# A change to a kernel

A Trainium2 kernel in Tile for eight cores. Each change is traced through the code before it is run; then its result is given, and at the end why.

## The inputs

From the reference program:

~~~python
D_MODEL = 1024
BATCH = 1
SEQ = 2048
DEPTH = 1
D_MIX = D_MODEL
D_CONV = D_MIX // 2
CONV_GROUPS = 8
CONV_WIDTH = 3
D_DELTA = D_MIX - D_CONV
DN_HEADS = 4
DN_HEAD_DIM = D_DELTA // DN_HEADS
DN_CONV_WIDTH = 4
DN_CHUNK = 64
N_GROUPS = 4
EXPERTS_PER_GROUP = 8
N_EXPERTS = N_GROUPS * EXPERTS_PER_GROUP
TOP_K = 2
D_EXPERT = D_MODEL // 4
MOE_BLOCK = 128
LN_EPS = 1e-5
RMS_EPS = 1e-6
DEEP_ALPHA = (2 * DEPTH) ** 0.25
DEEP_BETA = (8 * DEPTH) ** -0.25
IN_SPLITS = [D_CONV, D_CONV, D_CONV, 3 * D_DELTA, D_DELTA, DN_HEADS, DN_HEADS]
D_IN = sum(IN_SPLITS)
kernel_name = "hymba_conv_gdn_hiermoe_deepnorm_adaln"
_drawn_inputs = setup_float32
def setup_float32(seed: int = 0) -> dict:
    key = jax.random.key(0)
    ks = jax.random.split(key, 24)
    f32 = jnp.float32
    nrm = lambda k, shape, s: jax.random.normal(k, shape, f32) * s
    dt = jnp.exp(jax.random.uniform(ks[10], (DEPTH, DN_HEADS), f32, math.log(1e-3), math.log(1e-1)))
    return {
        "x": nrm(ks[0], (BATCH, SEQ, D_MODEL), 1.0),
        "c": nrm(ks[1], (BATCH, D_MODEL), 1.0),
        "w_ada": nrm(ks[2], (DEPTH, D_MODEL, 6 * D_MODEL), D_MODEL ** -0.5),
        "b_ada": nrm(ks[3], (DEPTH, 6 * D_MODEL), 0.01),
        "w_in": nrm(ks[4], (DEPTH, D_MODEL, D_IN), D_MODEL ** -0.5),
        "conv_w": nrm(ks[5], (DEPTH, CONV_WIDTH, D_CONV), CONV_WIDTH ** -0.5),
        "conv_norm_w": 1.0 + nrm(ks[6], (DEPTH, D_CONV), 0.01),
        "dn_conv_w": nrm(ks[7], (DEPTH, DN_CONV_WIDTH, 3 * D_DELTA), DN_CONV_WIDTH ** -0.5),
        "dn_A_log": jnp.log(jax.random.uniform(ks[8], (DEPTH, DN_HEADS), f32, 1.0, 16.0)),
        "dn_dt_bias": dt + jnp.log(-jnp.expm1(-dt)),
        "dn_norm_w": 1.0 + nrm(ks[9], (DEPTH, DN_HEAD_DIM), 0.01),
        "w_out": nrm(ks[11], (DEPTH, D_MIX, D_MODEL), D_MIX ** -0.5 * DEEP_BETA),
        "ln1_g": 1.0 + nrm(ks[12], (DEPTH, D_MODEL), 0.01),
        "ln1_b": nrm(ks[13], (DEPTH, D_MODEL), 0.01),
        "w_grp": nrm(ks[14], (DEPTH, D_MODEL, N_GROUPS), D_MODEL ** -0.5),
        "b_grp": nrm(ks[15], (DEPTH, N_GROUPS), 0.01),
        "w_exp": nrm(ks[16], (DEPTH, D_MODEL, N_EXPERTS), D_MODEL ** -0.5),
        "b_exp": nrm(ks[17], (DEPTH, N_EXPERTS), 0.01),
        "w_gate": nrm(ks[18], (DEPTH, N_EXPERTS, D_MODEL, D_EXPERT), D_MODEL ** -0.5),
        "w_up": nrm(ks[19], (DEPTH, N_EXPERTS, D_MODEL, D_EXPERT), D_MODEL ** -0.5),
        "w_down": nrm(ks[20], (DEPTH, N_EXPERTS, D_EXPERT, D_MODEL), D_EXPERT ** -0.5 * DEEP_BETA),
        "ln2_g": 1.0 + nrm(ks[21], (DEPTH, D_MODEL), 0.01),
        "ln2_b": nrm(ks[22], (DEPTH, D_MODEL), 0.01),
    }
def setup_float32(seed=0):
    import zlib
    import numpy as np
    out = dict(_drawn_inputs(seed))
    spreads = {}
    factors = {'b_ada': 3.171,
     'conv_norm_w': 8.0,
     'dn_norm_w': 8.0,
     'ln1_g': 3.837,
     'ln1_b': 3.66,
     'b_grp': 33.462,
     'b_exp': 8.0,
     'ln2_g': 30.684,
     'ln2_b': 31.103}
    for name, (base, spread) in spreads.items():
        noise = np.random.default_rng([zlib.crc32(name.encode()), seed]).standard_normal(out[name].shape)
        drawn = base * np.exp(spread * noise) if base else spread * noise
        out[name] = __import__('jax').numpy.asarray(drawn.astype(out[name].dtype))
    for name, factor in factors.items():
        out[name] = (out[name] * factor).astype(out[name].dtype)
    return out
def setup_inputs():
    return {k: jnp.asarray(v).astype(jnp.bfloat16) for k, v in setup_float32(0).items()}
~~~

## The kernel

This version passes the check below. Parts that the changes do not touch are left out, as marked.

~~~python
from contextlib import ExitStack
import numpy as np
from concourse import mybir
import concourse.bass as bass
from concourse.libnrt import CoreAddress, get_dma_mask_from_physical, logical_to_physical_core_id
F32, F16, BF, FR = mybir.dt.float32, mybir.dt.float16, mybir.dt.bfloat16, mybir.dt.float32r
ALU, ACT = mybir.AluOpType, mybir.ActivationFunctionType
G8 = [list(range(8))]
CAP = 48
ALPHA = 2.0 ** 0.25
LN_EPS, RMS_EPS = 1e-5, 1e-6
def input_shard_spec():
    return {}
def const_tables():
    i = np.arange(128)[:, None]
    j = np.arange(128)[None, :]
    t = [(i == j), (i <= j)]
    for lv in range(7):
        b = 1 << lv
        t.append(-1.0 * ((i // (2 * b) == j // (2 * b)) & ((i // b) % 2 == 1) & ((j // b) % 2 == 0)))
    t.append((i // 64 == j // 64) / 64.0)
    t.append((0 * i + j + 1)[:, :CAP])
    t.append(0 * i + 0 * j + 1.0)
    return np.concatenate([np.asarray(a, np.float32) for a in t], axis=1)
def kernel(tc, ins, outs):
# ... lines 26 to 31 left out
    V, S, G, T = nc.vector, nc.scalar, nc.gpsimd, nc.tensor
    def mm(o, l, r, start=True, stop=True):
        return T.matmul(o, l, r, start=start, stop=stop)
    def rsqrt(o, i, eps, tmp, scale=1.0):
        S.activation(tmp, i, ACT.Ln, bias=eps, scale=scale)
        S.activation(o, tmp, ACT.Exp, scale=-0.5)
    def after(i, j):
        tc.add_manual_dep(i.ins, j.ins.name, mybir.DependencyInfo(mybir.DependencyClass.NoSync, mybir.DependencyReason.DATA), reason="order")
    def silu(o, p, th, pc):
        V.tensor_scalar(pc, p, -40.0, None, ALU.max)
        first = S.activation(th, pc, ACT.Exp, scale=-1.0)
        S.activation(th, th, ACT.Ln, bias=1.0)
        S.activation(th, th, ACT.Exp, scale=-1.0)
        V.tensor_tensor(o, th, pc, ALU.mult)
        return first
    top = ExitStack()
    with top:
        per = top.enter_context(tc.sbuf_pool(name="persist", bufs=1))
        S.preload_act_table_set("natural_log_exp_and_others")
        epst = per.tile([128, 3], F32, name="epst")
# ... lines 52 to 54 left out
        K16 = per.tile([128, 11 * 128 + CAP], F16, name="K16")
        K32 = per.tile([128, 256], F32, name="K32")
# ... lines 57 to 59 left out
        identb = per.tile([128, 128], BF, name="identb")
        ones32 = per.tile([128, 128], F32, name="ones32")
        onesb = per.tile([128, 128], FR, name="onesb")
        modT = per.tile([128, 8, 6], F32, name="modT")
        modT48 = modT[:].rearrange("p r i -> p (r i)")
        prm = per.tile([128, 128], F32, name="prm")
        prmB = per.tile([128, 37], F32, name="prmB")
        xt = per.tile([128, 2, 1024], BF, name="xt")
        wo16 = per.tile([128, 8, 1024], F16, name="wo16", tag="wo16")
        wt = [per.tile([128, 6144], BF, name=f"wt{g}", tag=f"wt{g}") for g in range(4)]
        wr = per.tile([128, 8, 36], BF, name="wr")
        yT = per.tile([128, 8, 256], F16, name="yT")
        psp = top.enter_context(tc.psum_pool(name="ps", bufs=1))
        pmx = []
        with tc.manual_schedule(engines={mybir.EngineType.SP, mybir.EngineType.PE, mybir.EngineType.Pool}), tc.sbuf_pool(name="ph1", bufs=1) as p1, tc.sbuf_pool(name="wk", bufs=2) as wk:
            cnt = [0, 0, 5]
            def ps(dt=F32, n=512):
                cnt[0] += 1
                if cnt[0] % cnt[2] == 4:
                    return psp.tile([128, n], dt, name="ps", tag="pq3", bufs=1)
                return psp.tile([128, n], dt, name="ps", tag="ps", bufs=4)
            def pf(dt=F32, n=512):
                cnt[1] += 1
                return psp.tile([128, n], dt, name="pf", tag=f"pq{cnt[1] % 3}", bufs=1)
            prow = p1.tile([128, 128], BF, name="prow")
            prowB = p1.tile([37, 128], BF, name="prowB")
            crow = p1.tile([8, 128], BF, name="crow")
            browA = p1.tile([2, 128], BF, name="browA")
            browB = p1.tile([4, 128], BF, name="browB")
            wadaA = p1.tile([128, 8, 256], BF, name="wadaA", tag="hT")
            wadaB = p1.tile([128, 8, 512], BF, name="wadaB", tag="vkuw")
            xh = p1.tile([3, 1024], BF, name="xh", tag="Lm")
            wz = p1.tile([128, 8, 520], BF, name="wz")
            alog = p1.tile([128, 2, 4], BF, name="alog")
            hm = p1.tile([128, 1], F32, name="hm")
            wiv = ins["w_in"][0].rearrange("(k p) n -> p k n", p=128)
            def wcol(col):
                if col >= 3072:
                    return wz, col - 3072
                g = (2, 3, 0, 1)[col // 768]
                return wt[g][:].rearrange("p (k n) -> p k n", k=8), col % 768
            def load_win(a, b):
                t, o = wcol(a)
                nc.sync.dma_start(out=t[:, :, o:o + b - a], in_=wiv[:, :, a:b])
# ... lines 104 to 125 left out
            cc16 = p1.tile([128, 8, 2], F16, name="cc16")
            cT, cl = cc16[:, :, 0], cc16[:, :, 1]
            cs = p1.tile([128, 2, 8], F32, name="cs")
# ... lines 129 to 132 left out
            def ada_cols(p, wada, brow, n, o):
                for i in range(n):
                    for kk in range(8):
                        mm(p[:, 3 * i:3 * i + 2], wada[:, kk, i * 128:(i + 1) * 128], cc16[:, kk, :], kk == 0, kk == 7)
                    mm(p[:, 3 * i + 2:3 * i + 3], brow[:], identb[0:n, i:i + 1])
                V.reduce_sum(o, p[:, 0:3 * n].rearrange("p (i t) -> p i t", t=3), axis=mybir.AxisListType.X)
            mymod = p1.tile([128, 6], F32, name="mymod")
            modA = per.tile([128, 8, 2], F32, name="modA")
            modB = per.tile([128, 8, 4], F32, name="modB")
# ... lines 142 to 148 left out
            gate = p1.tile([1, 4], F32, name="gate")
# ... lines 150 to 168 left out
            brb = p1.tile([1, 36], BF, name="brb")
# ... lines 170 to 177 left out
            diagc = p1.tile([128, 12, 128], BF, name="diagc")
            dgq, dgk, dgv = [p1.tile([128, 16, 128], BF, name=n, tag=n) for n in ("dgq", "dgk", "dgv")]
            def build(eng, d, col):
                if eng == 0:
                    G.tensor_scalar_mul(d, identb[:], prm[:, col:col + 1])
                elif eng == 1:
                    V.tensor_scalar(d, identb[:], prm[:, col:col + 1], None, ALU.mult)
                else:
                    S.activation(d, identb[:], ACT.Copy, scale=prm[:, col:col + 1])
            def builds(*ds):
                for d, m0, engs in ds:
                    for m in range(4):
                        for t in range(4):
                            build(engs[t % 2], d[:, t * 4 + m, :], 12 + t * 12 + m0 + m)
# ... lines 192 to 196 left out
            hT = p1.tile([128, 8, 260], F16, name="hT", tag="hT")
            s1p = p1.tile([128, 8], F32, name="s1p")
# ... lines 199 to 209 left out
            hh = p1.tile([128, 8, 4], F32, name="hh")
# ... lines 211 to 214 left out
            for k in range(8):
                src = px[k // 4][:, (k % 4) * 256:(k % 4) * 256 + 256]
                if k >= 4:
                    S.activation(hT[:, k, 4:260], src, ACT.Identity, bias=modT48[:, k:k + 1], scale=s1p[:, k:k + 1])
                else:
                    V.tensor_scalar(hT[:, k, 4:260], src, s1p[:, k:k + 1], modT48[:, k:k + 1], ALU.mult, ALU.add)
            front.close()
            def inproj(o, col):
                w, q = wcol(col)
                for k in range(8):
                    mm(o, w[:, k, q:q + 128], hT[:, k, 1:260], k == 0, k == 7)
            ba = p1.tile([128, 2, 8], F32, name="ba")
            def ba_mm():
                pba = ps()
                for c in range(2):
                    for k in range(8):
                        mm(pba[:, c * 8:c * 8 + 8], hT[:, k, 4 + c * 128:132 + c * 128], wz[:, k, 512:520], k == 0, k == 7)
                V.tensor_copy(ba[:], pba[:, 0:16].rearrange("p (c e) -> p c e", c=2))
            def sc(name, dt=F32):
                return p1.tile([128, 2, 4], dt, name=name)
            aexp = p1.tile([128, 4], F32, name="aexp")
            sa, sb_, sg, beta, gc, ge, egc, eend, ekend, scw = [sc(n) for n in ("sa", "sb_", "sg", "beta", "gc", "ge", "egc", "eend", "ekend", "scw")]
            eIe = p1.tile([128, 8], F32, name="eIe")
            lnb, ngc = sc("lnb"), sc("ngc")
            dtb = p1.tile([128, 4], F32, name="dtb")
            dec16 = p1.tile([128, 4, 2, 128], F16, name="dec16", tag="dec16")
            decT16 = p1.tile([128, 4, 2, 128], F16, name="decT16")
            erow = p1.tile([128, 4, 256], F16, name="erow")
# ... lines 243 to 272 left out
            def decay_rows(hp):
                pr = ps()
                for h2 in range(2):
                    for c in range(2):
                        mm(pr[:, (h2 * 2 + c) * 128:(h2 * 2 + c + 1) * 128], sg[:, c, hp * 2 + h2:hp * 2 + h2 + 1].to_broadcast([128, 128]), triu32)
                return pr
            def decays(hp):
                pr = decay_rows(hp)
                dec = wk.tile([128, 2, 2, 128], F32, name="dec", tag="th", bufs=5)
                for h2 in range(2):
                    for c in range(2):
                        V.tensor_scalar(dec[:, h2, c], pr[:, (h2 * 2 + c) * 128:(h2 * 2 + c + 1) * 128], gc[:, c, hp * 2 + h2:hp * 2 + h2 + 1], 0.0, ALU.subtract, ALU.max)
                for h2 in range(2):
                    for c in range(2):
                        S.activation(dec16[:, hp * 2 + h2, c], dec[:, h2, c], ACT.Exp, scale=-1.0, bias=lnb[:, c, hp * 2 + h2:hp * 2 + h2 + 1])
            def decays_t(hp):
                pr = decay_rows(hp)
                decT = wk.tile([128, 2, 2, 128], F32, name="decT", tag="th", bufs=5)
                for h2 in range(2):
                    for c in range(2):
                        V.tensor_scalar(decT[:, h2, c], pr[:, (h2 * 2 + c) * 128:(h2 * 2 + c + 1) * 128], gc[:, c, hp * 2 + h2:hp * 2 + h2 + 1], 0.0, ALU.subtract, ALU.min)
                sl = slice(hp * 2, hp * 2 + 2)
                S.activation(erow[:, sl].rearrange("p h t -> p (h t)"), pr[:], ACT.Exp)
                S.activation(decT16[:, sl], decT[:], ACT.Exp)
                G.tensor_tensor(decT16[:, sl].rearrange("p h c t -> p (h c) t"), decT16[:, sl].rearrange("p h c t -> p (h c) t"),
                                triu.unsqueeze(1).to_broadcast([128, 4, 128]), ALU.mult)
            raws = {}
            def proj(col0, hp, halves=(0, 1)):
                if 0 in halves:
                    raws[col0, hp] = wk.tile([128, 2, 260], F16, name="raw", bufs=4)
                raw = raws[col0, hp]
                for i in halves:
                    p = ps()
                    inproj(p[:, 0:259], col0 + (hp * 2 + i) * 128)
                    S.copy(raw[:, i, 1:260], p[:, 0:259])
            later = []
            def taps(col0, dg, dst, hp, defer=False):
                raw = raws[col0, hp]
                pcv = ps()
                for i in range(2):
                    m = hp * 2 + i
                    for tap in range(4):
                        mm(pcv[:, i * 256:i * 256 + 256], dg[:, tap * 4 + m, :], raw[:, i, 1 + tap:257 + tap], tap == 0, tap == 3)
                th = wk.tile([128, 512], F32, name="th", tag="th", bufs=5)
                pc = wk.tile([128, 512], F32, name="pc", tag="th", bufs=5)
                later.append(lambda: silu(dst[:, hp * 2:hp * 2 + 2].rearrange("p h t -> p (h t)"), pcv[:], th[:], pc[:]))
                if not defer:
                    later.pop()()
            qT = p1.tile([128, 4, 256], F16, name="qT")
            kT = p1.tile([128, 4, 256], F16, name="kT")
            vT = p1.tile([128, 4, 256], F16, name="vT")
            sqs = {}
            def l2sq(dst, hp):
                f = dst[:, hp * 2:hp * 2 + 2].rearrange("p h t -> p (h t)")
                sq = wk.tile([128, 512], FR, name="sq")
                V.tensor_tensor(sq[:], f, f, ALU.mult)
                sqs[hp] = sq
            def l2n(dst, hp, cst):
                f = dst[:, hp * 2:hp * 2 + 2].rearrange("p h t -> p (h t)")
                p = ps()
                mm(p[:], onesb[:], sqs[hp][:])
                rs = wk.tile([128, 512], F32, name="rs", tag="th", bufs=5)
                lt = wk.tile([128, 512], F32, name="lt", tag="th", bufs=5)
                rsqrt(rs[:], p[:], epst[:, 0:1], lt[:])
                V.scalar_tensor_tensor(f, f, cst, rs[:], ALU.mult, ALU.mult)
            Lm = p1.tile([128, 4, 2, 128], F16, name="Lm", tag="Lm")
            def kk(hp):
                p = ps()
                for i in range(4):
                    h, c = hp * 2 + i // 2, i % 2
                    kk_ = kT[:, h, c * 128:c * 128 + 128]
                    mm(p[:, i * 128:i * 128 + 128], kk_, kk_)
                V.tensor_tensor(flat(Lm, hp), p[:], flat(dec16, hp), ALU.mult)
            def flat(t, hp):
                return t[:, hp * 2:hp * 2 + 2].rearrange("p h c t -> p (h c t)")
            def u3(t, hp):
                return t[:, hp * 2:hp * 2 + 2].rearrange("p h c t -> p (h c) t")
            vkuw = p1.tile([128, 2, 8, 256], F16, name="vkuw", tag="vkuw")
            vkb, uw = vkuw[:, 0], vkuw[:, 1]
            ke = p1.tile([128, 8, 128], F16, name="ke")
            qkT = p1.tile([128, 8, 128], F16, name="qkT")
            def prep_vk(hp):
                pv, pk = ps(F16, 1024), ps(F16, 1024)
                for p, src in ((pk, kT), (pv, vT)):
                    for i in range(4):
                        h, c = hp * 2 + i // 2, i % 2
                        T.transpose(p[:, i * 128:i * 128 + 128], src[:, h, c * 128:c * 128 + 128], ident)
                for i in range(4):
                    h, c = hp * 2 + i // 2, i % 2
                    S.activation(vkb[:, hp * 4 + i, 0:128], pv[:, i * 128:i * 128 + 128], ACT.Copy, scale=beta[:, c, h:h + 1])
                k4 = pk[:, 0:512].rearrange("p (h c t) -> p h c t", h=2, c=2)
                for o, g in ((vkb[:, hp * 4:hp * 4 + 4, 128:256], scw), (ke[:, hp * 4:hp * 4 + 4, :], ekend)):
                    V.tensor_tensor(o.rearrange("p (h c) t -> p h c t", c=2), k4, g[:, :, hp * 2:hp * 2 + 2].rearrange("p c h -> p h c").unsqueeze(3).to_broadcast([128, 2, 2, 128]), ALU.mult)
            def prep_qk(hp):
                p = ps()
                for i in range(4):
                    h, c = hp * 2 + i // 2, i % 2
                    mm(p[:, i * 128:i * 128 + 128], kT[:, h, c * 128:c * 128 + 128], qT[:, h, c * 128:c * 128 + 128])
                V.tensor_tensor(qkT[:, hp * 4:hp * 4 + 4].rearrange("p a b -> p (a b)"), p[:], flat(decT16, hp), ALU.mult)
            wexp = [None] * 4
            zz = p1.tile([128, 4, 256], F32, name="zz")
            G2, B2 = per.tile([128, 8], F32, name="G2"), per.tile([128, 8], F32, name="B2")
            wrg = per.tile([128, 8, 36], F32, name="wrg")
            rbias = per.tile([36, 1], F32, name="rbias")
            def ginproj(o, col):
                w, q = wcol(col)
                for k in range(8):
                    mm(o, w[:, k, q:q + 128], hT[:, k, 1:260], k == 0, k == 7)
                    if k % 4 == 3:
                        yield
            def load_expert(j):
                wexp[j] = per.tile([128, 6144], BF, name=f"wexp{j}", tag=f"wt{j}")
                for w, nm in enumerate(("w_gate", "w_up", "w_down")):
                    nc.sync.dma_start(out=wexp[j][:, w * 2048:w * 2048 + 2048].rearrange("p (k n) -> p k n", k=2 if w == 2 else 8),
                                      in_=ins[nm][0, bass.ds(pid * 4 + j, 1)].rearrange("o (k p) n -> p (o k) n", p=128))
            y1s = {}
            def zblock(m):
                pz = pf()
                yield from ginproj(pz[:, 0:259], 3072 + m * 128)
                th = wk.tile([128, 512], F32, name="thz")
                silu(zz[:, m, :], pz[:, 3:259], th[:, 0:256], th[:, 256:512])
            def modB_send():
                ppB = pf()
                mm(ppB[:, 0:37], prowB[:], identb[0:37, 0:37])
                V.tensor_copy(prmB[:], ppB[:, 0:37])
                ada_cols(pf(), wadaB, browB, 4, mymod[:, 2:6])
                with tc.collective(replica_groups=G8, shared_outs=[modB[:]], sems=1) as cc:
                    inc = cc.remote_dma_broadcast_einops(modB[:], mymod[:, 2:6], remote_sem=cc.sems[0], repeat="R p f -> S p R f")
                    cc.wait_inc(cc.sems[0], inc, acquire=[modB[:]])
            g1r = p1.tile([128, 1024], F32, name="g1r")
            blkb = p1.tile([128, 128], FR, name="blkb")
            wr32 = p1.tile([128, 8, 36], F32, name="wr32")
            def modB_use():
                V.tensor_copy(modT48[:, 16:48], mB)
                g1v = per.tile([128, 8], F32, name="g1v")
                V.tensor_scalar_mul(g1v[:], modT48[:, 16:24], 1.0 / ALPHA)
                g1h = per.tile([128, 2, 8], F16, name="g1h")
# ... lines 410 to 419 left out
                s2p = per.tile([128, 8], F32, name="s2p")
# ... lines 421 to 425 left out
            def fold(k):
                w_out = wk.tile([128, 1024], BF, name="w_out")
                nc.sync.dma_start(out=w_out[:], in_=ins["w_out"][0, k * 128:k * 128 + 128])
                G.tensor_tensor(wo16[:, k], w_out[:], g1r[:], ALU.mult)
            def router_w():
                V.tensor_copy(wr32[:], wr[:])
                V.tensor_tensor(wrg[:], wr32[:], G2[:].unsqueeze(2).to_broadcast([128, 8, 36]), ALU.mult)
                br32 = p1.tile([1, 36], F32, name="br32")
                V.tensor_copy(br32[:], brb[:])
                pb = pf()
                for k in range(8):
                    mm(pb[0:36, 0:1], wr32[:, k], B2[:, k:k + 1], k == 0, False)
                mm(pb[0:36, 0:1], br32[:], ones32[0:1, 0:1], False, True)
                V.tensor_copy(rbias[:], pb[0:36, 0:1])
            def convblock(m):
                i = m % 2
                if i == 0:
                    y1s[m // 2] = wk.tile([128, 2, 256], F32, name="y1")
# ... lines 444 to 446 left out
                csb = wk.tile([128, 260], F32, name="csb")
                S.copy(csb[:, 1:260], pC[:, 0:259])
                yield from ginproj(pU[:, 0:259], 1024 + m * 128)
                tcu = wk.tile([128, 260], F16, name="tcu")
# ... lines 451 to 453 left out
                bsb = wk.tile([128, 256], F32, name="bsb")
# ... lines 455 to 460 left out
            def convnorm(mp):
                y1 = y1s[mp]
                sq = wk.tile([128, 512], FR, name="sqc", tag="thz")
# ... lines 464 to 467 left out
                rs = wk.tile([128, 512], F32, name="rsc", tag="thz")
                lt = wk.tile([128, 512], F32, name="ltc", tag="thz")
# ... lines 470 to 473 left out
            def outproj_conv():
                cnt[2] = 1
                pmx.extend(psp.tile([128, 512], F32, name=f"pq{i}", tag=f"pq{i}", bufs=1) for i in range(4))
# ... lines 477 to 489 left out
                def with_folds(units):
                    for _ in units:
                        k = next(ks, None)
                        if k is not None:
                            fold(k)
                        yield
# ... lines 496 to 509 left out
            def fill(n):
                for _ in range(n):
                    next(fl, None)
# ... lines 513 to 534 left out
            QS = 128.0 ** -0.5
# ... lines 536 to 555 left out
            def mask_l(lv):
                for hp in range(2):
                    Lb = wk.tile([128, 4, 128], F16, name="Lb", bufs=8)
                    mk = K16[:, (2 + lv) * 128:(3 + lv) * 128].unsqueeze(1).to_broadcast([128, 4, 128])
                    eng = V if lv < 2 else G
                    eng.tensor_tensor(Lb[:], u3(Lm, hp), mk, ALU.mult)
                    Lbs[lv, hp] = Lb
            for lv in range(3):
                mask_l(lv)
            for lv in range(7):
# ... lines 566 to 568 left out
                if lv == 3:
                    Ie = p1.tile([128, 4, 2, 128], F16, name="Ie", tag="dec16")
# ... lines 571 to 573 left out
                for hp in range(2):
                    Lb = Lbs[lv, hp]
                    pz = ps()
                    for i in range(4):
                        mm(pz[:, i * 128:i * 128 + 128], Lb[:, i], ident if lv == 0 else Uc[hp][:, i])
                    if lv == 0:
                        Un = wk.tile([128, 4, 128], F16, name=f"U{hp}", bufs=2)
                        Tn = wk.tile([128, 4, 128], F16, name=f"T{hp}", bufs=2)
# ... lines 582 to 584 left out
                    else:
                        Z = wk.tile([128, 4, 128], F16, name="Z", bufs=3)
# ... lines 587 to 594 left out
                for hp in range(2):
                    Z = Zs[hp]
                    Un = wk.tile([128, 4, 128], F16, name=f"U{hp}", bufs=2)
                    Tn = wk.tile([128, 4, 128], F16, name=f"T{hp}", bufs=2) if lv < 6 else None
# ... lines 599 to 602 left out
                    if lv < 6:
# ... lines 604 to 609 left out
                        if hp:
                            S.copy(Tn[:].rearrange("p a b -> p (a b)"), pt[:])
                        else:
                            V.tensor_tensor(Tn[:].rearrange("p a b -> p (a b)"), pt[:], Tc[hp][:].rearrange("p a b -> p (a b)"), ALU.add)
                    Tc[hp], Uc[hp] = Tn, Un
                slots[2 * lv + 1]()
            for hp in range(2):
                for q in range(2):
                    p = ps()
                    for i in range(2):
                        mm(p[:, i * 256:i * 256 + 256], Uc[hp][:, q * 2 + i], vkb[:, hp * 4 + q * 2 + i, :])
                    (S.copy if q else V.tensor_copy)(uw[:, hp * 4 + q * 2:hp * 4 + q * 2 + 2].rearrange("p a b -> p (a b)"), p[:])
            AT = p1.tile([128, 8, 128], F16, name="AT")
            A0 = p1.tile([128, 4, 128], F16, name="A0")
            Bm = p1.tile([128, 8, 128], F16, name="Bm")
# ... lines 625 to 635 left out
            ex = p1.tile([128, 4, 2, 192], F16, name="ex", tag="dgk")
            exr = p1.tile([128, 8, 192], F16, name="exr", tag="dgq")
            Ssc = p1.tile([128, 8, 64], F16, name="Ssc")
            Sin = p1.tile([128, 4, 128], F16, name="Sin", tag="decT16")
            S0 = p1.tile([128, 8, 64], F16, name="S0")
# ... lines 641 to 652 left out
            GT = p1.tile([128, 8, 128], F16, name="GT", tag="Lm")
# ... lines 654 to 678 left out
            ones128 = p1.tile([128, 128], FR, name="ones128")
# ... lines 680 to 682 left out
            for hp in range(2):
                po = ps()
                for i in range(4):
# ... lines 686 to 688 left out
                    mm(o, uw[:, u, 0:128], qkT[:, u, :], True, False)
                    mm(o, Sin[:, h] if c else S0h[:, h], GT[:, u, :], False, True)
                sq = wk.tile([128, 512], FR, name="sq")
                S.activation(sq[:], po[:], ACT.Square)
# ... lines 693 to 695 left out
            for hp in range(2):
                p = ps()
                mm(p[:], ones128[:], sqo[hp][:])
                rs = wk.tile([128, 512], F32, name="rs32", tag="th", bufs=5)
                lt = wk.tile([128, 512], F32, name="lt", tag="th", bufs=5)
                rsqrt(rs[:], p[:], epst[:, 0:1], lt[:])
                t1 = wk.tile([128, 512], F32, name="t1", tag="th", bufs=5)
# ... lines 703 to 709 left out
def moe(tc, nc, ins, out, per, mm, E):
    V, S, G, T = nc.vector, nc.scalar, nc.gpsimd, nc.tensor
    yT, wo16, xt, prmB, modT48, rsqrt, silu, after, epst, ident, ident32, identb, ones32 = [E[n] for n in ("yT", "wo16", "xt", "prmB", "modT48", "rsqrt", "silu", "after", "epst", "ident", "ident32", "identb", "ones32")]
# ... lines 713 to 716 left out
    IT = CAP // 16
    NS = 8 * CAP
    AX = mybir.AxisListType
    EPE, EDVE, EACT = mybir.EngineType.PE, mybir.EngineType.DVE, mybir.EngineType.Activation
    with tc.sbuf_pool(name="m1", bufs=1) as p1, tc.sbuf_pool(name="mw", bufs=2) as wk, ExitStack() as order:
        order.enter_context(tc.manual_schedule(engines={EPE, EDVE, EACT}))
        def ps(dt=F32, n=512):
            return psp.tile([128, n], dt, name="ps", tag="ps", bufs=4)
        def pq(i):
            return psp.tile([128, 512], F32, name=f"pq{i}", tag=f"pq{i}", bufs=1)
        n16 = p1.tile([128, 2, 1024], F16, name="n16")
        nTs = p1.tile([128, 2, 8, 128], F32, name="nTs")
        gts = p1.tile([128, 2, 32], F32, name="gts")
        msk = p1.tile([128, 2, 32], F16, name="msk")
        for c in range(2):
            for k in range(4, 8):
                for hf in range(2):
                    mm(pmx[c * 2 + hf][:], yT[:, k, c * 128:c * 128 + 128], wo16[:, k, hf * 512:hf * 512 + 512], False, k == 7)
        lT = p1.tile([36, 256], F32, name="lT")
        rowt = p1.tile([128, 3, 1024], F16, name="rows")
        rowsb = p1.tile([128, 2, 1024], BF, name="rowsb")
        ag, ab, g2r, l2g, l2b = [rowt[:, j] for j in range(3)] + [rowsb[:, j] for j in range(2)]
        vec = p1.tile([128, 5, 8], F16, name="vec")
        V.tensor_scalar_mul(vec[:, 0], prmB[:, 0:8], ALPHA)
        V.tensor_scalar_mul(vec[:, 1], prmB[:, 8:16], ALPHA)
        V.tensor_copy(vec[:, 2], modT48[:, 40:48])
        V.tensor_copy(vec[:, 3], prmB[:, 16:24])
        V.tensor_copy(vec[:, 4], prmB[:, 24:32])
        def row_mm(js, bank=None, evs=None):
            for j in js:
                for hf in range(2):
                    p = ps() if bank is None else pq(bank + hf)
                    for k in range(4):
                        mm(p[:, k * 128:k * 128 + 128], vec[:, j, hf * 4 + k:hf * 4 + k + 1].to_broadcast([128, 128]), ident)
                    args = ((rowt[:, j] if j < 3 else rowsb[:, j - 3])[:, hf * 512:hf * 512 + 512], p[:])
                    S.copy(*args) if evs is None else evs.append(args)
        st = [wk.tile([128, 2, 6], F32, name="st") for c in range(2)]
        mv = [wk.tile([128, 2], F32, name="mv") for c in range(2)]
        rstd = [wk.tile([128, 1], F32, name="rstd") for c in range(2)]
        nmr = [wk.tile([128, 1], F32, name="nmr") for c in range(2)]
        n32 = [wk.tile([128, 1024], F32, name="n32", tag="t", bufs=2) for c in range(2)]
        def ln_scale(c):
            V.bn_aggr(mv[c][:], st[c][:].rearrange("p a b -> p (a b)"))
            rsqrt(rstd[c][:], mv[c][:, 1:2], epst[:, 2:3], rstd[c][:])
        def ln_shift(c):
            V.scalar_tensor_tensor(nmr[c][:], mv[c][:, 0:1], -1.0, rstd[c][:], ALU.mult, ALU.mult)
        def to_t(c, q):
            pt = ps()
            for k in range(4):
                T.transpose(pt[:, k * 128:k * 128 + 128], n32[c][:, (q * 4 + k) * 128:(q * 4 + k) * 128 + 128], ident32)
            return pt
        def from_t(c, q, pt):
            (S.copy if q else V.tensor_copy)(nTs[:, c, 4 * q:4 * q + 4].rearrange("p k t -> p (k t)"), pt[:])
        def logits(c):
            plT = ps()
            for k in range(8):
                mm(plT[0:36, 0:128], wrg[:, k], nTs[:, c, k], k == 0, k == 7)
            V.tensor_scalar(lT[:, c * 128:c * 128 + 128], plT[0:36, 0:128], rbias[:, 0:1], None, ALU.add)
        V.bn_stats(st[0][:, 0], pmx[0][:])
        V.bn_stats(st[0][:, 1], pmx[1][:])
        evs = []
        for _ in range(2):
            warm = ps()
            for q in range(2):
                mm(warm[:], ident, wo16[:, 0, 0:512])
        ln_scale(0)
        V.bn_stats(st[1][:, 0], pmx[2][:])
        ln_shift(0)
        for hf in range(2):
            S.activation(n32[0][:, hf * 512:hf * 512 + 512], pmx[hf][:], ACT.Identity, bias=nmr[0][:, 0:1], scale=rstd[0][:, 0:1])
        V.bn_stats(st[1][:, 1], pmx[3][:])
        ln_scale(1)
        ln_shift(1)
        G.tensor_copy(n16[:, 0], n32[0][:])
        t00, t01 = to_t(0, 0), to_t(0, 1)
        row_mm([0], 0, evs)
        V.tensor_scalar(n32[1][:, 0:512], pmx[2][:], mv[1][:, 0:1], rstd[1][:, 0:1], ALU.subtract, ALU.mult)
        from_t(0, 0, t00)
        S.activation(n32[1][:, 512:1024], pmx[3][:], ACT.Identity, bias=nmr[1][:, 0:1], scale=rstd[1][:, 0:1])
        from_t(0, 1, t01)
        G.tensor_copy(n16[:, 1], n32[1][:])
        t10, t11 = to_t(1, 0), to_t(1, 1)
        row_mm([1], 2, evs)
        from_t(1, 0, t10)
        from_t(1, 1, t11)
        for args in evs[0:2]:
            V.tensor_copy(*args)
        for args in evs[2:4]:
            S.copy(*args)
        logits(0)
        logits(1)
        pl = ps()
        for c in range(2):
            T.transpose(pl[:, c * 36:c * 36 + 36], lT[:, c * 128:c * 128 + 128], ident32[0:36, 0:36])
        order.close()
        order.enter_context(tc.manual_schedule(engines={EPE}))
        row_mm(range(2, 3))
        lo = p1.tile([128, 2, 36], F32, name="lo")
        V.tensor_copy(lo[:].rearrange("p c e -> p (c e)"), pl[:, 0:72])
        gm = wk.tile([128, 2], F32, name="gm")
        V.reduce_max(gm[:], lo[:, :, 0:4], axis=AX.X)
        pen = wk.tile([128, 2, 4], F32, name="pen")
        V.tensor_tensor(pen[:], lo[:, :, 0:4], gm[:].unsqueeze(2).to_broadcast([128, 2, 4]), ALU.is_lt)
        lm = wk.tile([128, 2, 4, 8], F32, name="lm")
        for c in range(2):
            V.scalar_tensor_tensor(lm[:, c], pen[:, c].unsqueeze(2).to_broadcast([128, 4, 8]), -1e30, lo[:, c, 4:36].rearrange("p (g e) -> p g e", g=4), ALU.mult, ALU.add)
        m8 = wk.tile([128, 2, 8], F32, name="m8")
        for c in range(2):
            V.max(m8[:, c], lm[:, c].rearrange("p g e -> p (g e)"))
        lmf = lm[:].rearrange("p c g e -> p c (g e)")
        V.tensor_tensor(msk[:], lmf, m8[:, :, 1:2].to_broadcast([128, 2, 32]), ALU.is_ge)
        pcu = ps()
        mm(pcu[:, 0:32], triu, msk[:, 0])
        mm(pcu[:, 32:64], triu, msk[:, 1], True, False)
        mm(pcu[:, 32:64], ones16, msk[:, 0], False, True)
        row_mm(range(3, 5))
        pos = p1.tile([128, 2, 32], F16, name="pos")
        V.tensor_tensor(pos[:].rearrange("p c e -> p (c e)"), pcu[:, 0:64], msk[:].rearrange("p c e -> p (c e)"), ALU.mult)
        posv = pos[:].rearrange("p c (s j) -> p (c s) j", j=4)
        OHa = p1.tile([128, 4, 16, CAP], F16, name="OHa", tag="OH")
        OH = [OHa[:, j] for j in range(4)]
        rxa = p1.tile([128, 4, 8, 8, CAP], F16, name="rxa", tag="rx")
        rx = [rxa[:, j] for j in range(4)]
        yra = per.tile([128, 2, IT, 1024], F16, name="yra", tag="wo16")
        yrb = p1.tile([128, 2, IT, 1024], F16, name="yrb")
        yr = [(yra, yrb)[j // 2][:, j % 2] for j in range(4)]
        PT = p1.tile([128, 4, IT, 256], F16, name="PT")
        acc = p1.tile([128, 2, 1024], F16, name="acc")
        lft = p1.tile([128, 2, 32], F32, name="lft")
        ovi = p1.tile([128, 1], mybir.dt.int32, name="ovi")
        def dispatch(j):
            V.tensor_tensor(OH[j], posv[:, :, j:j + 1].to_broadcast([128, 16, CAP]), iota.unsqueeze(1).to_broadcast([128, 16, CAP]), ALU.is_equal)
            sx = wk.tile([128, 8, 8, CAP], F16, name="sx")
            for k in range(8):
                p = ps()
                for c in range(2):
                    mm(p[:, 0:NS], n16[:, c, k * 128:k * 128 + 128], OH[j][:, c * 8:c * 8 + 8].rearrange("p s a -> p (s a)"), c == 0, c == 1)
                pv = p[:, 0:NS].rearrange("p (s a) -> p s a", a=CAP)
                if k % 2:
                    S.activation(sx[:, :, k, :], pv, ACT.Identity, bias=B2[:, k:k + 1], scale=G2[:, k:k + 1])
                else:
                    last = V.tensor_scalar(sx[:, :, k, :], pv, G2[:, k:k + 1], B2[:, k:k + 1], ALU.mult, ALU.add)
            with tc.collective(replica_groups=G8, shared_outs=[rx[j]], sems=1) as cc:
                i0 = cc.remote_dma_broadcast_einops(rx[j], sx[:], remote_sem=cc.sems[0], rearrange="R p S k a -> S p R k a")
                cc.wait_inc(cc.sems[0], i0, acquire=[rx[j]])
            return last
        def expert(j):
            hid = wk.tile([128, 2, IT, 8, 16], F16, name="hid")
            for f in range(2):
                pg, pu = ps(), ps()
                for k in range(8):
                    mm(pg[:, 0:NS], wexp[j][:, k * 256 + f * 128:k * 256 + f * 128 + 128], rx[j][:, :, k, :], k == 0, k == 7)
                for k in range(8):
                    mm(pu[:, 0:NS], wexp[j][:, 2048 + k * 256 + f * 128:2048 + k * 256 + f * 128 + 128], rx[j][:, :, k, :], k == 0, k == 7)
                th = wk.tile([128, NS], F32, name="th2")
                pcl = wk.tile([128, NS], F16, name="pcl")
                silu(th[:], pg[:, 0:NS], th[:], pcl[:])
                V.tensor_tensor(hid[:, f].rearrange("p i s a -> p s i a"), th[:].rearrange("p (s i a) -> p s i a", s=8, i=IT), pu[:, 0:NS].rearrange("p (s i a) -> p s i a", s=8, i=IT), ALU.mult)
            return hid
        def down(j, hid):
            ys = wk.tile([128, IT, 1024], F16, name="ys")
            parts = [(0, 1, 2)] if j < 3 else [(0,), (1,), (2,)]
            with tc.collective(replica_groups=G8, shared_outs=[yr[j]], sems=len(parts)) as cc:
                inc = []
                for n, part in enumerate(parts):
                    for i in part:
                        for hf in range(2):
                            p = ps()
                            for f in range(2):
                                mm(p[:], hid[:, f, i].rearrange("p s a -> p (s a)"), wexp[j][:, 4096 + f * 1024 + hf * 512:4096 + f * 1024 + hf * 512 + 512], f == 0, f == 1)
                            V.tensor_tensor(ys[:, i, hf * 512:hf * 512 + 512], p[:], g2r[:, hf * 512:hf * 512 + 512], ALU.mult)
                    a, b = part[0], part[-1] + 1
                    inc.append(cc.remote_dma_broadcast_einops(yr[j][:, a:b], ys[:, a:b], remote_sem=cc.sems[n], rearrange="R (S a) i f -> S (R a) i f", sizes={"a": 16, "S": 8, "R": 8}))
                for n, part in enumerate(parts):
                    cc.wait_inc(cc.sems[n], inc[n], acquire=[yr[j][:, part[0]:part[-1] + 1]])
        ovc = p1.tile([128, 1], F32, name="ovc")
        def count_left():
            pov = ps()
            mm(pov[:, 0:1], ones32[:], ovc[:])
            V.tensor_copy(ovi[:], pov[:, 0:1])
        def gates(last):
            dg = wk.tile([128, 2, 4], F32, name="dg")
            after(V.tensor_tensor(dg[:], lo[:, :, 0:4], gm[:].unsqueeze(2).to_broadcast([128, 2, 4]), ALU.subtract), last)
            eg = wk.tile([128, 2, 4], F32, name="eg")
            S.activation(eg[:], dg[:], ACT.Exp)
            eg_ = wk.tile([128, 2], F32, name="gs")
            V.reduce_sum(eg_[:], eg[:], axis=AX.X)
            d2 = wk.tile([128, 2], F32, name="d2")
            after(V.tensor_tensor(d2[:], m8[:, :, 1], m8[:, :, 0], ALU.subtract), last)
            S.activation(d2[:], d2[:], ACT.Exp)
            V.tensor_scalar_add(d2[:], d2[:], 1.0)
            V.tensor_tensor(d2[:], d2[:], eg_[:], ALU.mult)
            V.reciprocal(d2[:], d2[:])
            de = wk.tile([128, 2, 32], F32, name="de")
            after(V.tensor_tensor(de[:], lmf, m8[:, :, 0:1].to_broadcast([128, 2, 32]), ALU.subtract), last)
            S.activation(de[:], de[:], ACT.Exp)
            V.tensor_tensor(gts[:], msk[:], d2[:].unsqueeze(2).to_broadcast([128, 2, 32]), ALU.mult)
            V.tensor_tensor(gts[:], gts[:], de[:], ALU.mult)
            after(V.tensor_scalar(lft[:], pos[:], float(CAP), None, ALU.is_gt), last)
            V.reduce_max(ovc[:], lft[:], axis=AX.XY)
            V.tensor_tensor(lft[:], lft[:], gts[:], ALU.mult)
        def ptgate(j):
            gtv = gts[:].rearrange("p c (s j) -> p (c s) j", j=4)
            GO = wk.tile([128, IT, 16, 16], F16, name="GO")
            for i in range(IT):
                G.tensor_tensor(GO[:, i], OH[j][:, :, i * 16:i * 16 + 16], gtv[:, :, j:j + 1].to_broadcast([128, 16, 16]), ALU.mult)
            pt = ps(F16, 1024)
            for i in range(IT):
                for c in range(2):
                    T.transpose(pt[:, i * 256 + c * 128:i * 256 + c * 128 + 128], GO[:, i, c * 8:c * 8 + 8].rearrange("p s a -> p (s a)"), ident)
            S.copy(PT[:, j].rearrange("p i t -> p (i t)"), pt[:, 0:IT * 256])
        def residual():
            for c in range(2):
                G.tensor_tensor(acc[:, c], n16[:, c], ag, ALU.mult)
                G.tensor_tensor(acc[:, c], acc[:, c], ab, ALU.add)
        pacc = [pq(i) for i in range(4)]
        def combine(j, cs):
            for c in cs:
                for hf in range(2):
                    for i in range(IT):
                        mm(pacc[c * 2 + hf][:], PT[:, j, i, c * 128:c * 128 + 128], yr[j][:, i, hf * 512:hf * 512 + 512], j + i == 0, j == 3 and i == IT - 1)
        dispatch(0)
        dispatch(1)
        last = dispatch(2)
        residual()
        h0 = expert(0)
        gates(last)
        dispatch(3)
        down(0, h0)
        h1 = expert(1)
        ptgate(0)
        ptgate(1)
        count_left()
        down(1, h1)
        h2 = expert(2)
        ptgate(2)
        ptgate(3)
        combine(0, (0, 1))
        down(2, h2)
        h3 = expert(3)
        combine(1, (0, 1))
        down(3, h3)
        combine(2, (0, 1))
        for c in range(2):
            for hf in range(2):
                mm(pacc[c * 2 + hf][:], ident, acc[:, c, hf * 512:hf * 512 + 512], False, False)
        nov = nc.values_load(ovi[0:1, 0:1], min_val=0, max_val=128)
        with tc.If(nov > 0):
            hT2 = p1.tile([128, 8, 256], F16, name="hT2", tag="OH")
            for k in range(8):
                V.tensor_scalar(hT2[:, k].rearrange("p (c t) -> p c t", c=2), nTs[:, :, k, :], G2[:, k:k + 1], B2[:, k:k + 1], ALU.mult, ALU.add)
            V.memset(acc[:], 0.0)
            ecol = wk.tile([128, 32], F32, name="ecol")
            V.tensor_tensor(ecol[:], lft[:, 0], lft[:, 1], ALU.add)
            pec = ps()
            mm(pec[:, 0:32], ones32[:], ecol[:])
            key = wk.tile([128, 32], F32, name="ekey")
            V.tensor_scalar(key[:], pec[:, 0:32], 0.0, None, ALU.is_gt)
            nef = wk.tile([128, 1], F32, name="nef")
            V.reduce_sum(nef[:], key[:], axis=AX.X)
            eint = wk.tile([128, 33], mybir.dt.int32, name="eint", bufs=1)
            V.tensor_copy(eint[:, 32:33], nef[:])
            erk = wk.tile([128, 32], F32, name="erk")
            V.tensor_scalar(erk[:], iota[:, 0:32], -1.0, 64.0, ALU.mult, ALU.add)
            V.tensor_tensor(key[:], key[:], erk[:], ALU.mult)
            for r in range(4):
                V.max(erk[:, 8 * r:8 * r + 8], key[:])
                V.match_replace(key[:], erk[:, 8 * r:8 * r + 8], key[:], 0.0)
            V.tensor_scalar(erk[:], erk[:], -1.0, 63.0, ALU.mult, ALU.add)
            V.tensor_scalar_min(erk[:], erk[:], 31.0)
            V.tensor_copy(eint[:, 0:32], erk[:])
            nle = nc.values_load(eint[0:1, 32:33], min_val=0, max_val=32)
            with tc.For_i(0, nle, 1) as n:
                e = nc.values_load(eint[0:1, bass.ds(n, 1)], min_val=0, max_val=31)
                we = p1.tile([128, 6144], BF, name="we", tag="rx")
                for w, nm in enumerate(("w_gate", "w_up", "w_down")):
                    kk = 2 if w == 2 else 8
                    nc.sync.dma_start(out=we[:, w * 2048:w * 2048 + 2048].rearrange("p (k n) -> p k n", k=kk), in_=ins[nm][0, bass.ds(e, 1)].rearrange("o (k p) n -> p (o k) n", p=128))
                gcol = wk.tile([128, 2], F32, name="gcol")
                V.tensor_copy(gcol[:].unsqueeze(2), lft[:, :, bass.ds(e, 1)])
                hid = wk.tile([128, 2, 256], F16, name="hidf", tag="hid")
                for f in range(2):
                    pg, pu = ps(), ps()
                    for q, p in ((0, pg), (1, pu)):
                        for k in range(8):
                            o = q * 2048 + k * 256 + f * 128
                            mm(p[:, 0:256], we[:, o:o + 128], hT2[:, k, :], k == 0, k == 7)
                    th = wk.tile([128, NS], F32, name="th2")
                    pcl = wk.tile([128, NS], F16, name="pcl")
                    silu(th[:, 0:256], pg[:, 0:256], th[:, 0:256], pcl[:, 0:256])
                    V.tensor_tensor(hid[:, f], th[:, 0:256], pu[:, 0:256], ALU.mult)
                for c in range(2):
                    for hf in range(2):
                        p = ps()
                        for f in range(2):
                            o = 4096 + f * 1024 + hf * 512
                            mm(p[:], hid[:, f, c * 128:c * 128 + 128], we[:, o:o + 512], f == 0, f == 1)
                        tf = wk.tile([128, 512], F32, name="tf", bufs=1)
                        sl = slice(hf * 512, hf * 512 + 512)
                        V.scalar_tensor_tensor(tf[:], p[:], gcol[:, c:c + 1], g2r[:, sl], ALU.mult, ALU.mult)
                        V.tensor_tensor(acc[:, c, sl], acc[:, c, sl], tf[:], ALU.add)
            for c in range(2):
                for hf in range(2):
                    mm(pacc[c * 2 + hf][:], ident, acc[:, c, hf * 512:hf * 512 + 512], False, False)
        ob = p1.tile([128, 2, 1024], BF, name="ob")
        oall = [per.tile([128, 2, 2, 1024], BF, name=f"oall{q}", tag=f"wt{q}") for q in range(4)]
        rank = nc.partition_id()
        order.close()
        order.enter_context(tc.manual_schedule(engines={EPE, EDVE, EACT}))
        for c in range(2):
            combine(3, (c,))
        st = [wk.tile([128, 2, 6], F32, name="st") for c in range(2)]
        t16 = [wk.tile([128, 1024], F16, name="t16", tag="sx") for c in range(2)]
        def ln2(c):
            V.bn_aggr(mv[c][:], st[c][:].rearrange("p a b -> p (a b)"))
            rsqrt(rstd[c][:], mv[c][:, 1:2], epst[:, 1:2], rstd[c][:])
            V.scalar_tensor_tensor(nmr[c][:], mv[c][:, 0:1], -1.0, rstd[c][:], ALU.mult, ALU.mult)
        def scale2(c, hf):
            S.activation(t16[c][:, hf * 512:hf * 512 + 512], pacc[c * 2 + hf][:], ACT.Identity, bias=nmr[c][:, 0:1], scale=rstd[c][:, 0:1])
        def affine2(c, hf):
            sl = slice(hf * 512, hf * 512 + 512)
            V.tensor_tensor(t16[c][:, sl], t16[c][:, sl], l2g[:, sl], ALU.mult)
            V.tensor_tensor(ob[:, c, sl], t16[c][:, sl], l2b[:, sl], ALU.add)
        def direct2(c, hf):
            sl = slice(hf * 512, hf * 512 + 512)
            V.scalar_tensor_tensor(t16[c][:, sl], pacc[c * 2 + hf][:], mv[c][:, 0:1], l2g[:, sl], ALU.subtract, ALU.mult)
            V.scalar_tensor_tensor(ob[:, c, sl], t16[c][:, sl], rstd[c][:, 0:1], l2b[:, sl], ALU.mult, ALU.add)
        for c in range(2):
            for hf in range(2):
                V.bn_stats(st[c][:, hf], pacc[c * 2 + hf][:])
            ln2(c)
            scale2(c, 0)
            direct2(c, 1)
            affine2(c, 0)
        with tc.collective(replica_groups=G8, shared_outs=[o[:] for o in oall], sems=2) as cc:
            for c in range(2):
                with tc.If(rank == 0):
                    nc.sync.dma_start(out=out[0, c * 128:c * 128 + 128, :], in_=ob[:, c])
                for arm in tc.SwitchCoreId([mybir.EngineType.Pool], n=128):
                    base = arm.logical - arm.logical % 8
                    phys = [logical_to_physical_core_id(base + r, arm.node_id_4) for r in range(8)]
                    masks = [get_dma_mask_from_physical(ph, phys[0]) for ph in phys]
                    me = arm.logical % 8
                    peer = CoreAddress.from_physical(phys[0])
                    cc.remote_dma(oall[me // 2][:, me % 2, c], ob[:, c], remote_sem=cc.sems[c], pid=peer.pnc, routing_id=peer.rid, dma_engine_mask=masks[me])
                    if me == 0:
                        cc.wait_inc(cc.sems[c], sum(bin(m).count("1") for m in masks), acquire=[o[:, :, c] for o in oall])
                with tc.If(rank == 0):
                    for q in range(4):
                        lo_ = 1 if q == 0 else 0
                        nc.sync.dma_start(out=out[0].rearrange("(r c p) f -> p r c f", r=8, p=128)[:, 2 * q + lo_:2 * q + 2, c], in_=oall[q][:, lo_:2, c])
~~~

## The check

Each version is built for the chip and then run in the instruction-level simulator with its race detector on. The run must end, and the outputs must be finite and agree with the reference within bounds. A version can fail by a data race, a semaphore race, a deadlock, NaN or inf, wrong values, a read of memory that it has not written, or a refusal by the build. The simulator fills memory that was never written with NaN and refuses most reads of bytes that still belong to an earlier tile. Tile gives a tile its slot at its first write; tiles of one tag take their slots in the order in which the code first writes them, while other ready work may be reordered; a deadlock over slots is found when the kernel is built.

## Change 1, to the kernel above

~~~diff
--- before.py
+++ after.py
@@ -917,7 +917,7 @@
             V.tensor_tensor(lft[:], lft[:], gts[:], ALU.mult)
         def ptgate(j):
             gtv = gts[:].rearrange("p c (s j) -> p (c s) j", j=4)
-            GO = wk.tile([128, IT, 16, 16], F16, name="GO")
+            GO = wk.tile([128, IT, 16, 16], F16, name="GO", bufs=4)
             for i in range(IT):
                 G.tensor_tensor(GO[:, i], OH[j][:, :, i * 16:i * 16 + 16], gtv[:, :, j:j + 1].to_broadcast([128, 16, 16]), ALU.mult)
             pt = ps(F16, 1024)
@@ -946,11 +946,11 @@
         h1 = expert(1)
         ptgate(0)
         ptgate(1)
+        ptgate(2)
+        ptgate(3)
         count_left()
         down(1, h1)
         h2 = expert(2)
-        ptgate(2)
-        ptgate(3)
         combine(0, (0, 1))
         down(2, h2)
         h3 = expert(3)
~~~

### Trace

1. Hunk one: `GO` in `ptgate` gets `bufs=4` instead of the pool `mw`'s 2; tag "GO", SBUF, shape [128, 3, 16, 16] F16. Hunk two: `ptgate(2)` and `ptgate(3)` move from after `expert(2)` to before `count_left()`; this touches `GO`, PSUM tag "ps" (four banks), `PT[:, 2]`, `PT[:, 3]`, `OH[2]`, `OH[3]` and `gts`.

2. Are the moved reads written first? `OH[2]` comes from `dispatch(2)`, `OH[3]` from `dispatch(3)`, and `gts` from `gates(last)`. All are traced before `expert(1)`. `PT[:, j]` is still read only by `combine(j, ...)`, which stays later. No read moves ahead of its writer.

3. PSUM: `pt = ps(F16, 1024)` is 2048 bytes, one bank. Four ptgates take four "ps" slots in a row, then `count_left` takes the next. Trip j=0 fills 3 x 256 = 768 columns, and `S.copy(PT[:, j]...)` reads exactly `IT * 256` = 768. Each slot is freed by its S.copy, which needs only its transposes. j=3 is the same. `count_left` reuses a slot after an earlier copy. No cycle arises through these slots. The pq banks do not change: 4 + 4 = 8 banks in all.

4. PE is in manual order: `expert(1)`, eight ptgate groups (two chunks each per j), `count_left`, `down(1)`. Does a transpose of j=2 or 3 wait on a peer's answer that waits on this PE? Its inputs are GO from GpSimd, built from local `OH` and `gts`. `dispatch(3)`'s matmuls precede it on PE. No remote data of the later rounds is needed, so the order closes without a loop. GpSimd touches only SBUF here (GO, OH, gts), which is legal for it.

5. Space: one GO is 3 x 16 x 16 x 2 = 1536 bytes per partition. Two become four, so `mw` grows by 3072 bytes. Pools alive together in `moe` are `persist`, `m1` and `mw`, so the total is formed in bytes, tiles padded to 32.

6. `persist`: epst 32, K16 2912, K32 1024, identb 256, ones32 512, onesb 512, modT 192, prm 512, prmB 160, xt 4096, wo16 16384 (yra's 12288 shares it), wt0-3 4 x 12288 = 49152 (wexp and oall share), wr 576, yT 4096, modA 64, modB 128, G2 and B2 64, wrg 1152, rbias 32, g1v, g1h, s2p 96. Sum 81952 printed bytes; the omitted lines can only add.

7. `m1`: n16 4096, nTs 8192, gts 256, msk 128, lT 1024, rows 6144, rowsb 4096, vec 96, lo 288, OH 6144, rx 24576, yrb 12288, PT 6144, acc 4096, lft 256, ovi and ovc 64, pos 128, ob 4096. Sum 82112. `hT2` and `we` share the tags OH and rx.

8. `mw` before the change, two slots unless said: st 128, mv, rstd, nmr 192, t 8192, gm 64, pen 64, lm 512, m8 128, sx 12288, hid 3072, th2 3072, pcl 1536, ys 12288, dg, eg, gs, d2 256, de 512, GO 3072, ecol 256, ekey 256, nef 64, eint 160 (one slot), erk 256, gcol 64, tf 2048 (one slot). Sum 48480.

9. Before: 81952 + 82112 + 48480 = 212544. The Trainium skill's SBUF page gives 224 KiB active less 16 KiB of descriptor scratch, about 208 KiB = 212992 bytes. So the passing kernel fits with at most 448 bytes left, consistent with `bufs=1` on `tf` and `eint`. After: 212544 + 3072 = 215616, which is 2624 bytes over. Can a tag share hide it? GO has its own tag, and no other tile names it. The pools are open at once, since `per` outlives `moe` and `p1` and `wk` are in one `with`. The excess stands. The limit is stated as approximate, which is the remaining doubt.

10. Weighing: the moved calls are ordered by their data and deadlock nothing, so the reordering alone looks sound. The two added GO slots push the printed tiles past the usable partition bytes. That is met at allocation, before any run and on every schedule. The forecast is a build refusal for lack of SBUF space.

Verdict before the run: the build refuses it (chance of passing: 21 in 100).

### Result

The version was refused by the build.

~~~text
ValueError: Not enough space for pool "mw" with 50.34375 kb per partition, max_allocated=0 in MemoryType.SB. There was 47.625 kb per partition left
Pool allocated at kernel.py:812
~~~

## Trying a fix

Steps 5, 8 and 9 found it: 48480 + 3072 = 51552 bytes is the message's 50.34375 kb for "mw"; 47.625 kb left is 48768, so 2784 are missing. `bufs=4` did it. Tag "t" holds `n32`, dead by then, in two 4096-byte slots; each fits two GO blocks.

~~~diff
--- before.py
+++ after.py
@@ -916,7 +916,8 @@
             V.reduce_max(ovc[:], lft[:], axis=AX.XY)
             V.tensor_tensor(lft[:], lft[:], gts[:], ALU.mult)
+        GOs = [wk.tile([128, 2, IT, 16, 16], F16, name="GO", tag="t", bufs=2) for q in range(2)]
         def ptgate(j):
             gtv = gts[:].rearrange("p c (s j) -> p (c s) j", j=4)
-            GO = wk.tile([128, IT, 16, 16], F16, name="GO", bufs=4)
+            GO = GOs[j // 2][:, j % 2]
             for i in range(IT):
                 G.tensor_tensor(GO[:, i], OH[j][:, :, i * 16:i * 16 + 16], gtv[:, :, j:j + 1].to_broadcast([128, 16, 16]), ALU.mult)
~~~

Tag "GO" disappears, so "mw" needs 51552 - 6144 = 45408 bytes of 48768. All four blocks keep their own bytes. The new risk is slot reuse: the pairs follow `n32[0]` and `n32[1]`, whose last readers, the transposes, the evacuations and `G.tensor_copy`, precede `dispatch(0)`, so no wait closes a loop. The early `ptgate` calls read only local, written data. Little doubt remains. Chance of passing: 90 in 100.

The patched version passed the check.

The run confirms that the pool fits and that the moved `ptgate` calls pass; the patched version was not run on a chip. The patch cures the overflow. It keeps four separate GO blocks and both moves, giving up only the separate tag, whose blocks now share slots with `n32`. The forecast's "the evacuations" is false: `from_t` reads `pt`, so only the transposes and `G.tensor_copy` read `n32`.

## Why change 1 failed

The rule is the allocator's: a pool takes the sum of its tags, each costing `bufs` slots of its largest tile, and that sum must fit in what the pools opened before it leave. The moved `ptgate` calls add no bytes.

Before the change `GO` took the pool's default of two slots, and "mw" had 288 bytes to spare. That margin, and no rule of order, protected these lines.

On a chip. The build refuses this version, so no program exists and nothing reaches a chip.

The trace in hindsight. The forecast was right. Steps 8 and 9 decided it: the recounted `mw` sum is the message's figure to the byte.

Step 9 is false in "2624 bytes over": the message gives 2784. Its `persist` and `m1` sums give 164064, while 212992 - 48768 = 164224, so 160 bytes are missing if the limit is exactly 212992; step 6 had said omitted lines could add.

Step 4's "eight ptgate groups (two chunks each per j)" holds only as a count of (j, c) pairs, which the code does not group: there are four calls, each with 3 x 2 = 6 transposes, 24 in all.

The message does not print the limit itself, but it prints the bytes left for "mw", which removes step 9's doubt.

To carry over. When a change raises `bufs` on a tag, enlarges the tag's largest tile or adds a tag in a nearly full SBUF, sum every tag's slots in the pool times its padded largest tile and compare with the bytes left. A tile that comes later may fit in another tag's slots whose tiles have already been read.
